# A change to a kernel

A Trainium2 kernel in raw Bass. Each change is traced through the code before it is run; then its result is given, and at the end why.

## The inputs

From the reference program:

~~~python
D_MODEL = 1024
BATCH = 1
SEQ = 2048
DEPTH = 1
N_GROUPS = 5
HEAD_DIM = 64
GROUP_HEADS = 4
GROUP_W = GROUP_HEADS * HEAD_DIM
MIX_W = N_GROUPS * GROUP_W
N_MEM = 256
CHUNK = 128
CONV_K = 4
RWKV_DECAY_RANK = 16
RWKV_A_RANK = 16
EPS = 1e-6
A_COLS = (GROUP_W, GROUP_W, GROUP_W)
B_COLS = (GROUP_W, GROUP_W, GROUP_W, GROUP_HEADS, GROUP_W)
C_COLS = (2 * GROUP_W, GROUP_W, GROUP_HEADS, GROUP_HEADS, GROUP_W, GROUP_W)
D_COLS = (GROUP_W, RWKV_DECAY_RANK, GROUP_W, GROUP_W, RWKV_A_RANK, GROUP_W)
M_COLS = (GROUP_W, GROUP_W)
GROUP_COLS = (sum(A_COLS), sum(B_COLS), sum(C_COLS), sum(D_COLS), sum(M_COLS))
D_W = sum(D_COLS)
IN_COLS = sum(GROUP_COLS)
CTX_LEN = 256
GRID_W = 64
F_WIDTH = D_MODEL // 2
F_GROUPS = 4
F_GROUP_DIM = F_WIDTH // F_GROUPS
NA_WIDTH = D_MODEL - F_WIDTH
NA_HEADS = NA_WIDTH // HEAD_DIM
MIX_WIDTH = F_WIDTH + NA_WIDTH
IN_COLS_2 = 2 * F_WIDTH + 4 * NA_WIDTH
WIN_ROWS_MAX = 8
WIN_COLS = 16
NEG_INF = -1e30
_drawn_inputs = setup_inputs
def setup_inputs(seed=0):
    out = dict(first_inputs(seed))
    for name, value in second_inputs(seed + 1).items():
        if name != "x":
            out[name + "_2"] = value
    return out
def setup_inputs(seed=0):
    import zlib
    import numpy as np
    out = dict(_drawn_inputs(seed))
    spreads = {}
    factors = {'sgu_norm_g': 8.0,
     'sgu_b': 3.372,
     'fox_q_g': 8.0,
     'fox_k_g': 7.627,
     'mlstm_conv_b': 8.0,
     'mlstm_i_b': 200.0,
     'rwkv_w2': 6.821,
     'rwkv_a0': 6.398,
     'rwkv_k_k': 200.0,
     'rwkv_k_a': 2.72,
     'mem_norm_g': 8.0,
     'mem_q_g': 8.0,
     'mem_k_g': 8.0,
     'norm_g_2': 7.07,
     'b_ada_2': 3.529,
     'q_norm_g_2': 8.0,
     'k_norm_g_2': 8.0,
     'rel_bias_2': 47.178}
    for name, (base, spread) in spreads.items():
        noise = np.random.default_rng([zlib.crc32(name.encode()), seed]).standard_normal(out[name].shape)
        drawn = base * np.exp(spread * noise) if base else spread * noise
        out[name] = jnp.asarray(drawn.astype(out[name].dtype))
    for name, factor in factors.items():
        out[name] = (out[name] * factor).astype(out[name].dtype)
    return out
~~~

## The kernel

This version passes the check below. Parts that the changes do not touch are left out, as marked.

~~~python
from contextlib import ExitStack
import numpy as np
import concourse.bass as bass
from concourse import mybir
F32 = mybir.dt.float32
F32R = mybir.dt.float32r
U32 = mybir.dt.uint32
ALU = mybir.AluOpType
ACT = mybir.ActivationFunctionType
AX = mybir.AxisListType
P = 128
T = 2048
NT = T // P
# ... lines 14 to 21 left out
BANK = 512
PASSES = ((0, 0), (0, 1), (1, 0))
class Early:
    def __init__(self, nc, name):
        self.nc, self.name, self.ctx = nc, name, ExitStack()
    def sb(self, name, shape, dt=F32, side="left"):
        return self.ctx.enter_context(self.nc.sbuf_tensor(f"{self.name}_{name}", shape, dt, side=side))
    def ps(self, name, shape, dt=F32):
        return self.ctx.enter_context(self.nc.psum_tensor(f"{self.name}_psum_{name}", shape, dt))
class Phase:
    def __init__(self, nc, name):
        self.nc, self.name, self.ctx, self.memory, self.sems = nc, name, ExitStack(), ExitStack(), []
    def sb(self, name, shape, dt=F32, side="left"):
        return self.memory.enter_context(self.nc.sbuf_tensor(f"{self.name}_{name}", shape, dt, side=side))
    def ps(self, name, shape, dt=F32):
        return self.memory.enter_context(self.nc.psum_tensor(f"{self.name}_psum_{name}", shape, dt))
    def sem(self, name):
        s = self.ctx.enter_context(self.nc.semaphore(f"{self.name}_{name}"))
        self.sems.append(s)
        return s
# ... lines 42 to 54 left out
def along(column, n):
    return column.unsqueeze(2).to_broadcast([column.shape[0], column.shape[1], n])
# ... lines 57 to 82 left out
        sem = self.ph.sem
# ... lines 84 to 110 left out
def tile_pass_1(nc, d, g, begun):
    ph, xt, staging, x_in, w_in = begun.ph, begun.xt, begun.staging, begun.x_in, begun.w_in
    norm_gain, norm_in, STAGES = begun.norm_gain, begun.norm_in, begun.STAGES
    sb, sem = ph.sb, ph.sem
# ... lines 115 to 128 left out
        sb(n, [P, width], side="right") for n, width in (
            ("uv", 2 * GW), ("uv_2", 2 * GW), ("qkm", NQ * HD), ("qkm_2", NQ * HD), ("v_out", GW), ("c_out", 2 * GW),
            ("vn", GW), ("v2", GW), ("mixed", GW), ("y_out", GW), ("qkm2", NQ * HD)))
# ... lines 132 to 160 left out
    with nc.Block() as block:
        @block.sync
        def _(sp):
# ... lines 164 to 184 left out
            bias = bias_rows(sp, d, bias_copied)
# ... lines 186 to 194 left out
            for i in range(NT):
# ... lines 196 to 212 left out
                if i < LAST:
                    for _ in range(BIAS_ROWS):
                        rows_copied = next(bias, rows_copied)
# ... lines 216 to 257 left out
        def _(act):
            def square_x(i):
# ... lines 260 to 262 left out
                nc.scalar.activation(junk[:], xt[:], ACT.Square, scale=DM ** -0.5, accum_out=x_sq[:]).then_inc(x_sq_ready, 1)
# ... lines 264 to 321 left out
        def _(dve):
# ... lines 323 to 330 left out
            def v_norms(i):
# ... lines 332 to 337 left out
                nc.vector.tensor_tensor(heads(v2[:]), heads(v), along(v_rstd[:], HD), ALU.mult)
                dve.drain()
                nc.vector.tensor_tensor(vn[:], v2[:], sgu_gain[:], ALU.mult).then_inc(vn_ready, 1)
            def q_norms(i):
# ... lines 342 to 347 left out
                nc.vector.tensor_tensor(heads(qkm2[:]), heads(qkm[i % 2]), along(q_rstd[:], HD), ALU.mult)
                dve.drain()
                nc.vector.tensor_tensor(qkm[i % 2], qkm2[:], qk_gain[:], ALU.mult).then_inc(qkn_ready, 1)
            def y_outputs(i):
                dve.wait_ge(mix_ready, i + 1)
                nc.vector.tensor_tensor(heads(mixed[:]), heads(p_mix[:, 0:GW]), along(sgu_b[:], HD), ALU.add)
# ... lines 354 to 573 left out
        sb, sem = ph.sb, ph.sem
# ... lines 575 to 611 left out
        at = self.PRODUCTS[i][1] * self.HK
# ... lines 613 to 663 left out
class Gates:
    R, C = 2 * GH, NT
    def __init__(self, ph, nc, d):
        sb, sem = ph.sb, ph.sem
        self.nc, self.d = nc, d
        self.logit, self.i_gate, self.e, self.f_sum, self.a, self.run_max, self.w_inter, self.w_new, self.e_neg_m, self.before = (
            sb(n, [P, P]) for n in ("g_logit", "g_i", "g_e", "g_f_sum", "g_a", "g_run_max", "g_w_inter", "g_w_new", "g_e_neg_m",
                                    "g_before"))
        self.ones, self.fox = sb("g_ones", [P, P]), [sb(f"g_fox{n}", [P, P], F32R) for n in range(2)]
        self.bias, self.i_bias, self.off, self.prev, self.neg_end, self.carry = (
# ... lines 674 to 694 left out
    def load_consts(self, sp):
        sp.dma_start(self.bias[:], self.d["f_bias"]).then_inc(self.const_in, 16)
# ... lines 697 to 718 left out
    def log_sigmoid(self, act):
        act.wait_ge(self.abs_ready, 1)
        self.nc.scalar.activation(self.e[:], self.e[:], ACT.Exp)
        act.drain()
        self.nc.scalar.activation(self.e[:], self.e[:], ACT.Ln, bias=1.0).then_inc(self.ln_ready, 1)
    def exponentials(self, act):
        nc = self.nc
        act.wait_ge(self.args_ready, 1)
        nc.scalar.activation(self.w_inter[:], self.run_max[:], ACT.Exp, scale=-1.0, bias=self.prev[:])
        nc.scalar.activation(self.w_new[:], self.a[:], ACT.Exp, bias=self.neg_end[:])
        nc.scalar.activation(self.e_neg_m[:], self.e_neg_m[:], ACT.Exp, scale=-1.0)
        nc.scalar.activation(self.carry[:], self.carry[:], ACT.Exp)
# ... lines 731 to 741 left out
    def first_part(self, dve):
# ... lines 743 to 745 left out
        nc.vector.tensor_scalar(self.logit[:], self.logit[:], self.bias[:], None, ALU.add)
# ... lines 747 to 784 left out
    sb, sem = ph.sb, ph.sem
# ... lines 786 to 958 left out
class Plan:
    def __init__(self, nh, blocks_of, units_of, lag=None, parts=1):
        self.parts = parts
        self.steps, self.units, self.ends, self.unit_ends = [], [], [], []
        self.nh, self.before = nh, []
# ... lines 964 to 986 left out
        due.sort(key=lambda turn: turn[0:2])
        self.items = [(n, m) for _, _, n, m in due]
        self.before = [[] for _ in range(len(self.steps) + 4)]
        for i, turn in enumerate(due):
            self.before[turn[0]].append(i)
# ... lines 992 to 1000 left out
def interleave(*programs):
    turns = [[next(p, None), p] for p in programs]
    while turns := [t for t in turns if t[0] is not None]:
        turn = min(turns, key=lambda t: t[0])
        turn[0] = next(turn[1], None)
# ... lines 1006 to 1022 left out
def attention(nc, d, g, ph, plan, kT, v, loads, load_head, query_rows, key_rows, key_tops, y_dst, tri=None, key_bias=None, tables=None, fills=(), late_fills=(),
              s_bufs=3, m_bufs=2, o_bufs=2, m_banks=1, sums=None, inverses=None, begun=None, next_pass=None):
    sb, ps, sem = ph.sb, ph.ps, ph.sem
# ... lines 1026 to 1095 left out
    def on_gpsimd(pool):
# ... lines 1097 to 1121 left out
        for n in range(n_groups):
# ... lines 1123 to 1128 left out
            nc.gpsimd.tensor_tensor(diag[n % 2][:], g.ident[:].unsqueeze(1).to_broadcast([P, GROUP, P]),
                                    along(neg[:, n * GROUP:(n + 1) * GROUP], P), ALU.mult).then_inc(diag_ready, 1)
    def on_tensor(pe):
# ... lines 1132 to 1143 left out
        def unit(i):
            h, q, u, pieces, masked = plan.units[plan.items[i][1]]
            await_loads(tops_in, 0, h)
            out = p_m[i % m_bufs]
            await_taken(i - m_bufs)
            for at, k, n in pieces:
                last = nc.tensor.matmul(out[:, at:at + n], query_rows(h % 2, q1[h % 2])[:, u * P:(u + 1) * P],
                                        key_rows(h % 2)[:, k:k + n], start=True, stop=not masked)
            if masked:
                last = nc.tensor.matmul(out[:, at + n - P:at + n], ident[:], tri_q[:], start=False, stop=True)
            last.then_inc(unit_ready, 1)
# ... lines 1155 to 1162 left out
        def scores(s):
            h, q, b, lo, hi, first, _ = plan.steps[s]
            n, cols, out = plan.group(h, q), slice(q * BANK + lo, q * BANK + hi), p_s[s % s_bufs]
# ... lines 1166 to 1179 left out
            nc.tensor.matmul(out[:, lo:hi], kT[h % 2][:, at], q1[h % 2][:, cols], start=True, stop=False)
            if tri and b >= q * GROUP:
                nc.tensor.matmul(out[:, lo:lo + P], ident[:], tri_k[:], start=False, stop=False)
            if key_tops:
                nc.tensor.matmul(out[:, lo:hi], key_tops(h % 2)[:, at], q2[h % 2][:, cols], start=False, stop=True)\
                    .then_inc(s_ready, 1)
            else:
                nc.tensor.matmul(out[:, lo:hi], kT[h % 2][:, at], q2[h % 2][:, cols], start=False, stop=False)
# ... lines 1188 to 1201 left out
        if key_bias:
            key_bias.turn(pe, p_o[0])
        if not tables:
            pe.wait_ge(const_ready, 1)
        for s in range(n_steps + 2):
            yield s
            for i in plan.before[s] if s < len(plan.before) else ():
                if plan.items[i][1] is None:
                    spread(i)
                else:
                    unit(i)
# ... lines 1213 to 1216 left out
    def on_scalar(act):
# ... lines 1218 to 1231 left out
        for s in range(n_steps + 4):
# ... lines 1233 to 1242 left out
            if local_before[s + 1] > local_before[s]:
                act.wait_ge(biased, local_before[s + 1])
                nc.scalar.activation(out, out, ACT.Exp).then_inc(prob_ready, 1)
            else:
# ... lines 1247 to 1249 left out
                nc.scalar.activation(out, p_s[s % s_bufs][:, lo:hi], ACT.Exp,
                                     bias=key_bias.column(h, b) if key_bias else 0.0).then_inc(prob_ready, 1)
# ... lines 1252 to 1308 left out
class KeyBias:
    def __init__(self, ph, g, nc):
        self.nc, self.g = nc, g
        self.rows, self.cols = ph.sb("a_rows", [GH * NT, P]), ph.sb("a_cols", [P, GH * NT])
# ... lines 1313 to 1315 left out
    def turn(self, pe, bank):
        pe.wait_ge(self.rows_in, 16)
        n = GH * NT
        self.nc.tensor.transpose(bank[:, 0:n], self.rows[:], self.g.ident[0:n, 0:n]).then_inc(self.turned, 1)
        pe.wait_ge(self.ready, 1)
    def keep(self, dve, bank):
        dve.wait_ge(self.turned, 1)
        self.nc.vector.tensor_copy(self.cols[:], bank[:, 0:GH * NT]).then_inc(self.ready, 1)
    def column(self, h, b):
        return self.cols[:, h * NT + b:h * NT + b + 1]
# ... lines 1326 to 1329 left out
        sb, sem = self.ph.sb, self.ph.sem
# ... lines 1331 to 1417 left out
GRID_W = 64
# ... lines 1419 to 1434 left out
def side_inputs(nc, d, g):
    ph = Phase(nc, "side")
    sb, ps, sem = ph.sb, ph.ps, ph.sem
# ... lines 1438 to 1460 left out
        sem(n) for n in ("x_sq_ready", "x_rstd_ready", "xs_ready", "xT_ready", "slot_ready"))
    k_ready, v_ready, v_out_ready, k_sq_ready, k_rstd_ready, kn_ready, kT_ready, kT_out_ready = (
        sem(n) for n in ("k_ready", "v_ready", "v_out_ready", "k_sq_ready", "k_rstd_ready", "kn_ready", "kT_ready", "kT_out_ready"))
    v_stored, kT_stored = ([sem(f"{n}{b}") for b in range(2)] for n in ("v_stored", "kT_stored"))
    with nc.Block() as block:
# ... lines 1466 to 1545 left out
        def _(act):
            def square(i):
# ... lines 1548 to 1551 left out
                nc.scalar.activation(xs[i % 2][:], src.xt[:, j, :], ACT.Square, scale=DM ** -0.5, accum_out=x_sq[i][:])\
                    .then_inc(x_sq_ready, 1)
            def fill(i):
# ... lines 1555 to 1562 left out
                scale = mem_scale if src is mem else g.scale_c
                for k in range(KB):
                    nc.scalar.activation(x_slot[i % 2][:, k * P:(k + 1) * P], p_xT[:, k, :], ACT.Identity, scale=scale[:, k:k + 1],
                                         bias=0.0 if src is mem else g.shift_c[:, k:k + 1])
# ... lines 1567 to 1600 left out
        def _(dve):
# ... lines 1602 to 1607 left out
            def dot(n, of, out):
                dve.wait_ge(ada_in[n % ADA_BUFS], 16 * (n // ADA_BUFS + 1))
                dve.drain()
                nc.vector.tensor_tensor_reduce(junk[:], ada_w[n % ADA_BUFS][:], cond[:, of, :], 1.0, 0.0, ALU.mult, ALU.add, out)\
# ... lines 1612 to 1618 left out
            def scales(i, scale, shift):
# ... lines 1620 to 1623 left out
                return nc.vector.scalar_tensor_tensor(scale[:], mod[:, KB:2 * KB, i], 1.0, g_cols[:], ALU.add, ALU.mult)
# ... lines 1625 to 1634 left out
            def k_scaled(i):
                W, gain = tiles[i][0].W, tiles[i][0].gain
                dve.wait_ge(k_rstd_ready, i + 1)
                nc.vector.tensor_tensor(heads(k2[:, 0:W]), heads(kn[i % 2][:, 0:W]), along(k_rstd[:, 0:W // HD], HD), ALU.mult)
# ... lines 1639 to 1726 left out
def bias_rows(sp, d, copied):
    low, high = WIN_C // 2, GRID_W - WIN_C // 2 + 1
    def of_query(q):
        mid, full = d["rel_mid"][:, :, GRID_W - 1 - q:2 * GRID_W - 1 - q], d["rel_bias"]
        if low <= q < high:
            return [(0, GRID_W, mid)]
        if q < low:
            return [(0, WIN_C, full[:, :, WIN_C - 1 - q:2 * WIN_C - 1 - q]), (WIN_C, GRID_W, mid[:, :, WIN_C:])]
        first = GRID_W - WIN_C
        return [(0, first, mid[:, :, 0:first]), (first, GRID_W, full[:, :, first - q + WIN_C - 1:first - q + 2 * WIN_C - 1])]
    def of_key(k):
        mid, full = d["rel_mid_rev"][:, :, GRID_W - 1 - k:2 * GRID_W - 1 - k], d["rel_bias_rev"]
        if k < WIN_C:
            return [(0, low, full[:, :, WIN_C - 1 - k:WIN_C - 1 - k + low]), (low, GRID_W, mid[:, :, low:])]
        if k < GRID_W - WIN_C:
            return [(0, GRID_W, mid)]
        return [(0, high, mid[:, :, 0:high]), (high, GRID_W, full[:, :, high - k + WIN_C - 1:GRID_W - k + WIN_C - 1])]
# ... lines 1744 to 1754 left out
        sb, sem = self.early.sb, self.ph.sem
# ... lines 1756 to 1769 left out
def tile_pass_2(nc, d, g, begun):
    ph, early, MB, BUFFERS = begun.ph, begun.early, begun.MB, begun.BUFFERS
    staging, y, yT, z, yz_in, w_in = begun.staging, begun.y, begun.yT, begun.z, begun.yz_in, begun.w_in
    sb, sem = ph.sb, ph.sem
# ... lines 1774 to 1794 left out
        sem(n) for n in ("yT_ready", "o_ready", "x_sq_ready", "x_rstd_ready", "xs_ready", "xT_ready", "x_filled", "combined_ready",
                         "taken"))
# ... lines 1797 to 1822 left out
    with nc.Block() as block:
# ... lines 1824 to 1948 left out
        def _(act):
# ... lines 1950 to 1952 left out
            def fill(j, b):
# ... lines 1954 to 1956 left out
                for k in range(KB):
                    nc.scalar.activation(slot[b][:, k, :], p_x[:, k, :], ACT.Identity, scale=g.scale_x[:, k:k + 1],
                                         bias=g.shift_x[:, k:k + 1])
                act.drain().then_inc(x_filled, 1)
            def tile(j, b, first, last, second=False):
# ... lines 1962 to 1965 left out
                nc.scalar.activation(xs[:], x[b][:], ACT.Square, scale=DM ** -0.5, accum_out=x_sq[:]).then_inc(x_sq_ready, 1)
# ... lines 1967 to 2069 left out
def feature_pass_2(nc, d, g, ph, fp, of_fourier):
    sb, ps, sem = ph.sb, ph.ps, ph.sem
# ... lines 2072 to 2093 left out
    SETS = [1 if n % 2 else 2 if of == "qk" and n % 4 else 0 for n, (_, _, of) in enumerate(items)]
# ... lines 2095 to 2103 left out
    with nc.Block() as block:
        @block.sync
        def _(sp):
            def store(n):
                half, j, of = items[n]
                columns = slice(half * HT, (half + 1) * HT)
                for b in (1, 0):
                    done = stored[SETS[n]][b]
                    if of == "qk":
# ... lines 2113 to 2117 left out
                    elif of == "v":
# ... lines 2119 to 2122 left out
                    elif of == "in":
# ... lines 2124 to 2202 left out
        def _(act):
# ... lines 2204 to 2222 left out
            def roots(n):
                for b in (1, 0):
                    act.wait_ge(spread_in[b], 16 * (among(n, "qk") + 1))
                    nc.scalar.activation(spread[b][:], spread[b][:], ACT.Sqrt, scale=1.0 / HD, bias=g.eps[:]).then_inc(roots_ready[b], 1)
# ... lines 2227 to 2246 left out
        def _(dve):
            def norm(n, b):
# ... lines 2249 to 2294 left out
            for n in range(LAST + 1):
# ... lines 2296 to 2307 left out
                norm(n - 1, 1)
                norm(n - 1, 0)
# ... lines 2310 to 2325 left out
def fourier(nc, d, g, at_start):
    ph, ch, w4, const_in = at_start.ph, at_start.ch, at_start.w4, at_start.const_in
    sb, ps, sem = ph.sb, ph.ps, ph.sem
# ... lines 2329 to 2346 left out
    turns_raw, turns, scale = sb("turns_raw", [1, P]), sb("turns", [1, P], F32R), sb("scale", [P, 2], F32R)
# ... lines 2348 to 2366 left out
    with nc.Block() as block:
# ... lines 2368 to 2406 left out
        def _(pool):
            nc.gpsimd.memset(u[:, :, T:T + 1], 0.0)
            pool.drain().then_inc(padded, 1)
            nc.gpsimd.memset(raw(scale[:]), (T * P) ** -0.5)
# ... lines 2411 to 2427 left out
        def _(pe):
# ... lines 2429 to 2453 left out
            for i, (parity, b) in enumerate(GROUPS_OUT):
# ... lines 2455 to 2475 left out
                if i == 1:
                    pe.wait_ge(z_low, 4 * NQ_T)
                    for part in range(2):
                        for a in range(NQ_T):
                            nc.tensor.matmul(p_b[7][0:2, :], scale[:], z_parts[part][:, 0, a, :], start=(part == 0 and a == 0), stop=False)
                    for part in range(2):
                        last = nc.tensor.matmul(p_b[7][0:2, :], scale[0:1, :], row_parts[:, part, :], start=False, stop=(part == 1))
# ... lines 2483 to 2608 left out
        sb, sem = self.ph.sb, self.ph.sem
# ... lines 2610 to 2625 left out
        at = slice(part * HD, (part + 1) * HD)
# ... lines 2627 to 2699 left out
        sb, sem = self.ph.sb, self.ph.sem
# ... lines 2701 to 2763 left out
        at = slice(b * HD, (b + 1) * HD)
# ... lines 2765 to 2772 left out
def final_pass(nc, d, g, out_weights, begun):
    ph, y, yT, z, x1, inv, yz_in, x1_in = (begun.ph, begun.y, begun.yT, begun.z, begun.x1, begun.inv, begun.yz_in, begun.x1_in)
    sb, ps, sem = ph.sb, ph.ps, ph.sem
# ... lines 2776 to 2789 left out
    with nc.Block() as block:
# ... lines 2791 to 2817 left out
        def _(pe):
            def turn(j, b, order):
                pe.wait_ge(yz_in[b], 80 * (j + 1))
                for k in range(KB // 2):
                    rows = y[b][:, k * P:(k + 1) * P]
                    if order is g.ident:
                        last = nc.tensor.transpose(p_t[b][:, k, :], rows, order[:])
                    else:
                        last = nc.tensor.matmul(p_t[b][:, k, :], rows, order[:], start=True, stop=True)
                last.then_inc(t_ready[b], 1)
# ... lines 2828 to 2843 left out
            def pair(j, order, order_next, first=False):
                turn(j, 1, order)
                project(j, 0, first)
                turn(j + 1, 0, order_next)
                project(j, 1)
            FIRST_FLIPPED = PAIRS // 2
            turn(0, 0, g.ident)
# ... lines 2851 to 2857 left out
            turn(PAIRS - 1, 1, flip)
# ... lines 2859 to 2924 left out
F_B, F_KK, F_R, F_V, F_RK, F_K = range(6)
NF = 6
NB = GW // P
RANK = 16
DECAY = float(np.exp(-0.5))
CELL = 32
# ... lines 2931 to 2934 left out
class Cells:
# ... lines 2936 to 2940 left out
    def place(self, ph):
        self.low, self.x = (ph.sb(n, [P, N_CELLS // P, CELL, CELL]) for n in ("cells_low", "cells_x"))
        self.less = ph.sb("cells_less", [P, N_CELLS // P, CELL * CELL // 4])
        self.stored, self.low_in, self.x_stored = (ph.sem(f"cells_{n}") for n in ("stored", "low_in", "x_stored"))
        self.x_done = [ph.sem(f"cells_x{a}_done") for a in range(N_CELLS // P)]
    def eliminate(self, queue, engine, a):
# ... lines 2947 to 2953 left out
        for j in range(CELL - 1):
            yield self.FIRST + j / self.STEPS
            shape = [P, CELL - 1 - j, j + 1]
            less = self.less[:, a, 0:(CELL - 1 - j) * (j + 1)].rearrange("p (i k) -> p i k", k=j + 1)
            below = x[:, j + 1:, 0:j + 1]
            queue.drain()
            engine.tensor_tensor(less, low[:, j + 1:, j:j + 1].to_broadcast(shape),
                                 x[:, j:j + 1, 0:j + 1].to_broadcast(shape), ALU.mult)
            queue.drain()
            last = engine.tensor_tensor(below, below, less, ALU.subtract)
# ... lines 2964 to 2967 left out
        for part, at in enumerate(self.STORED_AT):
# ... lines 2969 to 2991 left out
def mlstm(nc, d, g, first, factors):
    sb, ps, sem = first.ph.sb, first.ph.ps, first.ph.sem
    VW = HD + 1
    NB = GW // P
    TURN, LEAD, AFTER = 10, 8, 1
    qk = [first.qk, sb("qk1", [P, 2 * NB, P])]
# ... lines 2998 to 3004 left out
    cols = sb("cols", [P, 4 * GH])
    kw = sb("kw", [P, GW])
    arg, e, sm = sb("arg", [P, GH, P]), sb("e", [P, GH, P]), sb("sm", [P, GH, P])
    state = sb("state", [P, NB, 2 * VW])
# ... lines 3009 to 3015 left out
    p_sums = p_t[:, 0:NB * NT * 2]
# ... lines 3017 to 3019 left out
    names = ("pe_done", "o_used", "pad_ready", "t_ready", "cols_ready", "st_ready", "max_ready", "arg_ready", "e_ready",
             "mask_ready", "sm_ready", "kw_ready", "num_ready", "inter_ready", "state_out", "state_ready", "nd_done",
             "gate_in", "gate_ready", "gate_free", "h_sq_ready", "h_rstd_ready", "h_in", "m_ready", "m_stored", "inter_kept")
    (pe_done, o_used, pad_ready, t_ready, cols_ready, st_ready, max_ready, arg_ready, e_ready, mask_ready, sm_ready,
# ... lines 3024 to 3076 left out
    def on_scalar(act):
# ... lines 3078 to 3080 left out
        nc.scalar.activation(carry[:], p_max[:, :, 0:NT], ACT.Copy, scale=-1.0).then_inc(carry_ready, 1)
        for c in range(NT):
# ... lines 3083 to 3087 left out
            for half in range(2):
                at = slice(half * HD, (half + 1) * HD)
                nc.scalar.activation(k_pad[at, half::2, :], qk[b][at, NB:2 * NB, :], ACT.Copy)
# ... lines 3091 to 3094 left out
            nc.scalar.activation(gate[:], o_in[b][:], ACT.Exp, scale=-1.0).then_inc(gate_in, 1)
            act.drain().then_inc(o_used, 1)
            act.wait_ge(arg_ready, c + 1)
            nc.scalar.activation(e[:], arg[:], ACT.Exp).then_inc(e_ready, 1)
    def on_tensor(pe):
# ... lines 3100 to 3105 left out
        for c in range(NT):
# ... lines 3107 to 3112 left out
            for n in range(NB):
                nc.tensor.transpose(p_t[:, n * P:(n + 1) * P], qk[b][:, NB + n, :], g.ident[:])
# ... lines 3115 to 3121 left out
            pe.wait_ge(arg_ready, c + 1)
            pe.wait_ge(state_ready, c + 1)
            for n in range(NB):
# ... lines 3125 to 3134 left out
            for n in range(NB):
# ... lines 3136 to 3147 left out
        for n in range(NB):
# ... lines 3149 to 3151 left out
            factors.sum_squares(pe, n, p_sums)
    def on_vector(dve):
# ... lines 3154 to 3157 left out
        for c in range(NT):
            yield TURN * c + 1 - LEAD
            dve.wait_ge(t_ready, c + 1)
            nc.vector.tensor_copy(cols[:], p_t[:, GW:GW + 4 * GH])
            dve.drain()
            a, w_inter, w_new, e_neg_m = (cols[:, n * GH:(n + 1) * GH] for n in range(4))
            nc.vector.scalar_tensor_tensor(heads(kw[:]), heads(p_t[:, 0:GW]), HD ** -0.5, along(w_new, HD),
# ... lines 3165 to 3168 left out
            dve.drain().then_inc(arg_ready, 1)
            yield TURN * c + 3 - LEAD
            dve.wait_ge(inter_ready, c + 1)
            nc.vector.tensor_tensor(nd[:], p_inter[:, 0:GH * VW].rearrange("p (h d) -> p h d", d=VW), along(w_inter, VW),
# ... lines 3173 to 3175 left out
            for n in range(NB):
# ... lines 3177 to 3199 left out
            nc.vector.tensor_tensor(heads(h_tmp[:]), nd2[:, :, 0:HD], along(inv[:], HD), ALU.mult)
# ... lines 3201 to 3210 left out
            nc.vector.tensor_tensor(heads(h_tmp[:]), heads(h1[:]), along(h_rstd[:], HD), ALU.mult)
# ... lines 3212 to 3216 left out
        factors.keep_sums(dve, p_sums)
    return on_sync, on_gpsimd, on_tensor, on_scalar, on_vector
class Factors:
    STACK, SECOND = 3 * RANK, 64
    LOW = SECOND + STACK
    def __init__(self, ph, nc, d):
        self.nc, self.d, self.ph = nc, d, ph
        self.mu, self.cols, self.head_sel = (
            ph.sb(n, shape, side="right") for n, shape in (("mu", [self.LOW, 1]), ("cols", [P, NB, 5]), ("head_sel", [P, 2])))
        self.norm_sq, self.norm = (ph.sb(n, [P, NB, NT, 2], side="right") for n in ("norm_sq", "norm"))
        self.up, self.up_parts = ph.sb("up", [self.LOW, GW], side="right"), ph.sb("up_parts", [self.LOW, GW], F32R, side="right")
        self.ahead = ExitStack()
        def right(name, dt=F32):
            return self.ahead.enter_context(nc.sbuf_tensor(f"cells_{name}", [P, T], dt, side="right"))
# ... lines 3231 to 3237 left out
        self.k_in = [ph.sem(f"k{n}_in") for n in range(NB)]
# ... lines 3239 to 3244 left out
    def place(self):
        self.ahead.close()
        self.big = self.ph.sb("big", [P, NF, NB, T], side="right")
        self.to_next = self.ph.sb("to_next", [P, NB, NT], side="right")
# ... lines 3249 to 3257 left out
    def keep_sums(self, dve, sums):
        dve.wait_ge(self.sums_ready, NB)
        self.nc.vector.tensor_scalar(self.norm_sq[:].rearrange("p n c h -> p (n c h)"), sums, 1e-24, None, ALU.max)\
            .then_inc(self.clamped, 1)
    def preparation(self, first):
# ... lines 3263 to 3265 left out
        def on_sync(sp):
# ... lines 3267 to 3272 left out
            sp.dma_start(self.up[:], d["rwkv_up"]).then_inc(self.const_in, 16)
            sp.dma_start(self.cols[:], d["rwkv_cols"]).then_inc(self.cols_in, 16)
            yield first + 4
            for n in range(NB):
                sp.dma_start(self.k[n][:], d["rwkv_T"][GW + n * P:GW + (n + 1) * P, :]).then_inc(self.k_in[n], 16)
        def on_gpsimd(pool):
# ... lines 3279 to 3289 left out
            nc.gpsimd.tensor_copy(self.up_parts[:], self.up[:])
            pool.drain()
            for at in self.blocks((2,)):
                nc.gpsimd.tensor_tensor(self.up_parts[at], self.up[at], self.up_parts[at], ALU.subtract)
# ... lines 3294 to 3296 left out
        def on_scalar(act):
# ... lines 3298 to 3300 left out
            nc.scalar.activation(self.sq[0][:], self.k[0][:], ACT.Square, scale=self.cols[:, 0, 2:3]).then_inc(self.sq_ready, 1)
# ... lines 3302 to 3310 left out
            nc.scalar.activation(self.sq[1][:], self.k[1][:], ACT.Square, scale=self.cols[:, 1, 2:3]).then_inc(self.sq_ready, 1)
# ... lines 3312 to 3314 left out
        def on_vector(dve):
            yield first + 10
            dve.wait_ge(self.low_in, 16 * 7)
            nc.vector.tensor_tensor(low_s[:, 1:T], low[:, 0:T - 1], low[:, 1:T], ALU.subtract)
            nc.vector.tensor_scalar(low_s[:, 0:1], low[:, 0:1], -1.0, None, ALU.mult)
            yield first + 14
            dve.drain()
            nc.vector.scalar_tensor_tensor(low_s, low_s, self.mu[:], low, ALU.mult, ALU.add).then_inc(self.shifted, 1)
            for i, at in enumerate(self.blocks((0,))):
                yield first + 28 + 4 * i
                dve.wait_ge(self.low_high, 1)
                nc.vector.tensor_tensor(self.low_parts[at], self.low_s[at], self.low_parts[at], ALU.subtract)
            dve.drain().then_inc(self.low_ready, 1)
            yield 2 * T
            dve.wait_ge(self.root_ready, 1)
            nc.vector.reciprocal(self.norm[:], self.norm_sq[:])
        return on_sync, on_gpsimd, on_tensor, on_scalar, on_vector
def rwkv_factors(nc, d, g, ph, factors, cells):
    sb, ps, sem = ph.sb, ph.ps, ph.sem
    big, to_next, cols = factors.big, factors.to_next, factors.cols
# ... lines 3335 to 3341 stand in the diff
        sg = until_exps.enter_context(nc.sbuf_tensor("rfac_sg", [P, NB, T], F32))
    cells.place(ph)
    p_w, p_a = ps("w", [P, W]), ps("a", [P, W])
    up, low_parts = factors.up_parts, factors.low_parts
    of_w, of_a = (slice(at, at + factors.STACK) for at in (0, factors.SECOND))
    v_in, r_in = sem("v_in"), [sem(f"r{n}_in") for n in range(NB)]
    consts_ready = sem("consts_ready")
    w_ready, sg_ready, a_ready, a_done, spread_ready, wide_ready, kk_done, b_ready = (
        sem(n) for n in ("w_ready", "sg_ready", "a_ready", "a_done", "spread_ready", "wide_ready", "kk_done", "b_ready"))
    arg_ready, less_ready, exp_ready, scaled, rest_scaled, mid_ready, cells_out, cells_kept = (
        sem(n) for n in ("arg_ready", "less_ready", "exp_ready", "scaled", "rest_scaled", "mid_ready", "cells_out", "cells_kept"))
    def unit(u):
        group, n = divmod(u, NB)
        return n, slice(group * W, (group + 1) * W), slice(group * CHUNKS, (group + 1) * CHUNKS)
    def chunks(ap):
        return ap.rearrange("p (c t) -> p c t", t=P)
    def turn(u):
        return 1.5 * u - 2
    def on_sync(sp):
        yield -20
        for n in range(NB):
            sp.dma_start(big[:, F_R, n, :], d["rwkv_T"][n * P:(n + 1) * P, :]).then_inc(r_in[n], 16)
        yield 2.5
        sp.wait_ge(sg_ready, UNITS)
        sp.wait_ge(a_done, UNITS)
        for n in range(NB):
            sp.dma_start(big[:, F_V, n, :], d["rwkv_T"][2 * GW + n * P:2 * GW + (n + 1) * P, :]).then_inc(v_in, 16)
        yield from cells.transfers(sp, (cells_kept, 2 * UNITS))
        sp.wait_ge(v_in, 16 * NB)
        yield from cells.back_too(sp)
    def on_gpsimd(pool):
        yield -20
        nc.gpsimd.memset(not_first[:], 1.0)
        nc.gpsimd.memset(to_next[:], 1.0)
        pool.drain()
        nc.gpsimd.memset(chunks(not_first[:])[:, :, 0:1], 0.0)
        pool.drain().then_inc(consts_ready, 1)
        tri = spread[0][:].rearrange("p c h d -> p (c h d)").rearrange("p (f t) -> p f t", t=P)
        nc.gpsimd.memset(tri, 1.0)
        pool.drain()
        for first_of, base in ((0, -1), (1, 0)):
            nc.gpsimd.affine_select(out=tri[:, first_of::2, :], in_=tri[:, first_of::2, :], compare_op=ALU.is_ge, fill=0.0,
                                    base=base, pattern=[[0, 2], [1, P]], channel_multiplier=-1)
        pool.drain()
        nc.gpsimd.tensor_copy(factors.keep[:], tri)
        pool.drain()
        def spread_norm(u):
            n, _, at = unit(u)
            if u >= 2:
                pool.wait_ge(wide_ready, u - 1)
            nc.gpsimd.tensor_copy(spread[u % 2][:], norm[:, n, at, :].unsqueeze(3).to_broadcast([P, CHUNKS, 2, HD]))\
                .then_inc(spread_ready, 1)
        def scale(u):
            n, at, _ = unit(u)
            pool.wait_ge(exp_ready, u + 1)
            for f, by in ((F_R, tmp), (F_K, cum)):
                nc.gpsimd.tensor_tensor(big[:, f, n, at], big[:, f, n, at], by[u % 2][:], ALU.mult)
            pool.drain().then_inc(rest_scaled, 1)
        yield -8
        for u in range(2):
            spread_norm(u)
        for u in range(UNITS):
            n, at, _ = unit(u)
            yield turn(u) + 0.3
            pool.wait_ge(kk_done, u + 1)
            nc.gpsimd.tensor_tensor(big[:, F_B, n, at], big[:, F_KK, n, at], big[:, F_B, n, at], ALU.mult).then_inc(b_ready, 1)
            pool.wait_ge(arg_ready, u + 1)
            nc.gpsimd.tensor_tensor(sg[:, n, at], cum[u % 2][:], sg[:, n, at], ALU.subtract).then_inc(less_ready, 1)
            if u + 2 < UNITS:
                spread_norm(u + 2)
            if u:
                scale(u - 1)
        yield turn(UNITS - 1) + 1.6
        scale(UNITS - 1)
        yield from cells.eliminate(pool, nc.gpsimd, 1)
    def on_tensor(pe):
        yield -20
        pe.wait_ge(factors.up_ready, 2)
        pe.wait_ge(factors.low_ready, 1)
        for u in range(UNITS):
            n, at, _ = unit(u)
            if u:
                pe.wait_ge(a_done, u)
            nc.tensor.matmul(p_a[:], up[of_a, n * P:(n + 1) * P], low_parts[of_a, at], start=True, stop=True).then_inc(a_ready, 1)
            if u:
                pe.wait_ge(sg_ready, u)
            nc.tensor.matmul(p_w[:], up[of_w, n * P:(n + 1) * P], low_parts[of_w, at], start=True, stop=True).then_inc(w_ready, 1)
        def widen(u):
# ... lines 3430 to 3432 left out
            else:
                pe.wait_ge(sg_ready, UNITS)
            for c in range(CHUNKS):
                last = nc.tensor.transpose(p_w[:, c * P:(c + 1) * P], spread[u % 2][:, c].rearrange("p h d -> p (h d)"), g.ident[:])
            last.then_inc(wide_ready, 1)
        def cell_products(u, half):
            n, at, _ = unit(u)
            rows = slice(half * HD, (half + 1) * HD)
            if u == 0 and half == 0:
                pe.wait_ge(a_done, UNITS)
# ... lines 3443 to 3445 left out
            for c in range(CHUNKS):
                of_chunk = slice(at.start + c * P, at.start + (c + 1) * P)
                last = nc.tensor.matmul(p_a[:, c * P:(c + 1) * P], big[rows, F_KK, n, of_chunk], big[rows, F_B, n, of_chunk],
                                        start=True, stop=True)
            last.then_inc(cells_out, 1)
        events = sorted([(turn(u) - 0.7, widen, (u,)) for u in range(UNITS)]
                        + [(turn(u) + 2.6 + 0.7 * half, cell_products, (u, half)) for u in range(UNITS) for half in range(2)],
                        key=lambda e: e[0])
        for at, what, args in events:
            yield at
            what(*args)
    def on_scalar(act):
        yield -20
        act.wait_ge(factors.cols_in, 16)
        for u in range(UNITS):
            n, at, _ = unit(u)
            act.wait_ge(a_ready, u + 1)
            nc.scalar.activation(big[:, F_B, n, at], p_a[:], ACT.Sigmoid, bias=cols[:, n, 1:2]).then_inc(a_done, 1)
# ... lines 3464 to 3479 stand in the diff
            act.wait_ge(cells_out, 2 * u + half + 1)
            for b in range(CELLS):
                rows = slice(b * CELL, (b + 1) * CELL)
                dst = cells.diagonal[rows].rearrange("p (c h) j -> p c h j", h=GH)[:, at, 2 * n + half, :]
                nc.scalar.activation(dst, chunks(p_a[rows])[:, :, rows], ACT.Copy)
# ... lines 3485 to 3494 stand in the diff
            what(*args)
        yield from cells.back(act)
    def on_vector(dve):
        def arguments(u):
            n, at, of = unit(u)
            b = u % 2
            k_in, k, r, kk, rk, k_b = factors.k[n][:, at], *(big[:, f, n, at] for f in (F_K, F_R, F_KK, F_RK, F_B))
            if u == 0:
                dve.wait_ge(a_done, UNITS)
                dve.wait_ge(sg_ready, UNITS)
            if u < NB:
                dve.wait_ge(r_in[u], 16)
                dve.wait_ge(factors.cols_in, 16)
                dve.wait_ge(consts_ready, 1)
            nc.vector.tensor_scalar(rk, k_b, 1.0, cols[:, n, 3:4], ALU.subtract, ALU.mult)
            dve.wait_ge(wide_ready, u + 1)
            nc.vector.scalar_tensor_tensor(kk, k_in, cols[:, n, 2:3], p_w[:], ALU.mult, ALU.mult)
            dve.drain().then_inc(kk_done, 1)
            nc.vector.scalar_tensor_tensor(k, rk, 1.0, k_in, ALU.add, ALU.mult)
            if u >= 2:
# ... lines 3515 to 3525 stand in the diff
            kk, k_b = big[:, F_KK, n, at], big[:, F_B, n, at]
            dve.wait_ge(exp_ready, u + 1)
            dve.wait_ge(b_ready, u + 1)
            nc.vector.tensor_tensor(kk, kk, sg[:, n, at], ALU.mult)
            nc.vector.tensor_tensor(k_b, k_b, cum[b][:], ALU.mult)
            nc.vector.tensor_copy(to_next[:, n, of], chunks(tmp[b][:])[:, :, P - 1])
# ... lines 3532 to 3538 stand in the diff
        for at, what, args in events:
            yield at
            what(*args)
        yield from cells.eliminate(dve, nc.vector, 0)
    return on_sync, on_gpsimd, on_tensor, on_scalar, on_vector
def rwkv_chunks(nc, d, g, factors, cells, next_pass):
    ph = Phase(nc, "rwkv")
    sb, ps, sem = ph.sb, ph.ps, ph.sem
    AHEAD = 3
    big, to_next, keep, head_sel = factors.big, factors.to_next, factors.keep, factors.head_sel
    prod = [sb(f"prod{b}", [P, GH, 4, P]) for b in range(AHEAD)]
    x, xT = ([sb(f"{n}{b}", [P, GH, P]) for b in range(AHEAD)] for n in ("x", "xT"))
    xl5, xl6 = sb("xl5", [P, GH, HD]), sb("xl6", [P, GH, P])
    tok, v, bonus = ([sb(f"{n}{b}", shape) for b in range(AHEAD)] for n, shape in
                     (("tok", [P, 2, GW]), ("v", [P, GW]), ("bonus", [P, GH])))
    cells_T = sb("cells_T", [P, NT * GH, CELL])
    state = [sb(f"state{b}", [P, NB, P]) for b in range(2)]
# ... lines 3556 to 3588 left out
    with nc.Block() as block:
# ... lines 3590 to 3609 left out
        def _(pool):
# ... lines 3611 to 3628 left out
            def norm(c):
# ... lines 3630 to 3633 left out
                nc.gpsimd.tensor_tensor(heads(y4[:]), heads(v[c % AHEAD][:]), along(bonus[c % AHEAD][:], HD), ALU.mult)\
# ... lines 3635 to 3641 left out
            for c in range(-2, NT):
                if c + 2 < NT:
                    fill(c + 2)
                if c >= 1:
                    norm(c - 1)
            norm(NT - 1)
        @block.scalar
        def _(act):
            def zero(ap, done):
                blocks = ap.rearrange("p (n t) -> p n t", t=P)
                nc.scalar.activation(blocks, g.ident[:].unsqueeze(1).to_broadcast([P, blocks.shape[1], P]), ACT.Copy, scale=0.0)
# ... lines 3653 to 3672 left out
            def keep_xl5(c):
# ... lines 3674 to 3677 left out
                for a in range(2):
                    nc.scalar.activation(xl5[cell(2 * a + 1), :, cell(a)], out[cell(2 * a + 1), :, cell(a)], ACT.Copy, scale=-1.0)
                act.drain().then_inc(xl5_ready, 1)
            def keep_xl6(c):
# ... lines 3682 to 3684 left out
                nc.scalar.activation(xl6[HD:P, :, 0:HD], each_head(p_xl[HD:P, GW:2 * GW]), ACT.Copy, scale=-1.0)\
# ... lines 3686 to 3689 left out
            for c in range(-2, NT):
# ... lines 3691 to 3695 left out
                if c >= 0:
# ... lines 3697 to 3699 left out
                    nc.scalar.activation(removed[:], p_u[:, GW:2 * GW], ACT.Copy, scale=-1.0).then_inc(removed_ready, 1)
# ... lines 3701 to 3712 left out
        def _(pe):
# ... lines 3714 to 3724 left out
            def turn(c):
                await_bank(pe, c, GH)
                for i, f in enumerate((F_B, F_K)):
                    for n in range(NB):
                        at = i * GW + n * P
                        last = nc.tensor.transpose(bank_of(c, GH)[:, at:at + P], of_chunk(c, n, f), g.ident[:])
                last.then_inc(tok_out, 1)
                await_bank(pe, c, GH + 1)
                out = bank_of(c, GH + 1)
                for n in range(NB):
                    nc.tensor.transpose(out[:, n * P:(n + 1) * P], of_chunk(c, n, F_V), g.ident[:])
                for n in range(NB):
                    last = nc.tensor.matmul(out[:, GW + 2 * n:GW + 2 * n + 2], of_chunk(c, n, F_RK), head_sel[:], start=True, stop=True)
                last.then_inc(v_out, 1)
# ... lines 3739 to 3767 left out
            def through_state(c):
# ... lines 3769 to 3773 left out
                for n in range(NB):
# ... lines 3775 to 3786 left out
            def next_state(c):
                pe.wait_ge(tok_ready, c + 1)
                pe.wait_ge(removed_ready, c + 1)
                for n in range(NB):
# ... lines 3791 to 3795 left out
            def outputs(c):
                if c:
                    pe.wait_ge(y_ready, c)
                for n in range(NB):
# ... lines 3800 to 3806 left out
            for c in range(-2, NT):
# ... lines 3808 to 3822 left out
                if far:
                    turn(c + 2)
# ... lines 3825 to 3831 left out
        def _(dve):
# ... lines 3833 to 3854 left out
            def scale_state(c):
# ... lines 3856 to 3858 left out
                for n in range(NB):
                    for half in range(2):
                        at = slice(half * HD, (half + 1) * HD)
                        nc.vector.tensor_scalar(state[(c + 1) % 2][at, n, at], p_s[at, n * P + half * HD:n * P + (half + 1) * HD],
                                                to_next[at, n, c:c + 1], None, ALU.mult)
                dve.drain().then_inc(state_ready, 1)
            def norm(c):
# ... lines 3866 to 3872 left out
                nc.vector.tensor_tensor(heads(y3[:]), heads(y[c % 2][:]), along(y_rstd[:], HD), ALU.mult)
# ... lines 3874 to 3881 left out
            for c in range(-2, NT):
# ... lines 3883 to 3890 left out
                if c >= 1:
                    norm(c - 1)
# ... lines 3893 to 3899 left out
            norm(NT - 1)
    ph.close()
def rwkv(nc, d, g, ph, factors):
    factors.place()
    cells = Cells(ph, nc, d)
    with_memory = Phase(nc, "mem")
    run_together(nc, rwkv_factors(nc, d, g, with_memory, factors, cells), mem_attention(nc, d, g, with_memory))
    with_memory.close()
    next_pass = SecondPass(nc, d)
    rwkv_chunks(nc, d, g, factors, cells, next_pass)
# ... lines 3910 to 3953 left out
def build(nc, arrays, phases):
    scratch = {n: nc.dram_tensor(f"scratch_{n}", shape, F32, kind="Internal").ap() for n, shape in SCRATCH.items()}
    d, g = {**arrays, **scratch}, OnChip()
    with ExitStack() as ctx:
        def sb(name, shape):
            return ctx.enter_context(nc.sbuf_tensor(name, shape, F32))
# ... lines 3960 to 3963 left out
def all_phases(nc, d, g, sb):
# ... lines 3965 to 3969 left out
    factors = Factors(of_cells, nc, d)
    run_together(nc, fox_attention(nc, d, g, first_causal), mlstm(nc, d, g, first_causal, factors), factors.preparation(100))
    ph.close()
    token_ph, fp = tile_pass_2(nc, d, g, rwkv(nc, d, g, of_cells, factors))
# ... lines 3974 to 3986 left out
    at = {}
# ... lines 3988 to 3991 left out
        at[name] = slice(col, col + width)
# ... lines 3993 to 4075 left out
~~~

## The check

Each version is built for the chip and then run in the instruction-level simulator with its race detector on. The run must end, and the outputs must be finite and agree with the reference within bounds. A version can fail by a data race, a semaphore race, a deadlock, NaN or inf, wrong values, a read of memory that it has not written, or a refusal by the build. The simulator fills memory that was never written with NaN and refuses most reads of bytes that still belong to an earlier tile.

## Change 1, to the kernel above

~~~diff
--- before.py
+++ after.py
@@ -3335,7 +3335,8 @@
     W, UNITS = BANK, NB * (T // BANK)
     CHUNKS = W // P
     not_first = sb("not_first", [P, W])
-    norm, mid = factors.norm, sb("mid", [P, NB, NT])
+    norm = factors.norm
+    mid_up, mid_down = (sb(f"mid_{n}", [P, NB, NT]) for n in ("up", "down"))
     spread = [sb(f"spread{b}", [P, CHUNKS, 2, HD]) for b in range(2)]
     cum, tmp = ([sb(f"{n}{b}", [P, W]) for b in range(2)] for n in ("cum", "tmp"))
     with ExitStack() as until_exps:
@@ -3464,16 +3465,22 @@
             act.wait_ge(w_ready, u + 1)
             nc.scalar.activation(sg[:, n, at], p_w[:], ACT.Sigmoid, bias=cols[:, n, 0:1]).then_inc(sg_ready, 1)
         def exps(u):
-            n, at, _ = unit(u)
+            n, at, of = unit(u)
             b = u % 2
             act.wait_ge(arg_ready, u + 1)
             if u >= 2:
                 act.wait_ge(scaled, u - 1)
                 act.wait_ge(rest_scaled, u - 1)
-            nc.scalar.activation(tmp[b][:], cum[b][:], ACT.Exp, scale=-DECAY)
+            less = chunks(sg[:, n, at])
+            for c in range(CHUNKS):
+                nc.scalar.activation(chunks(tmp[b][:])[:, c], chunks(cum[b][:])[:, c], ACT.Exp, scale=-DECAY,
+                                     bias=mid_up[:, n, of.start + c:of.start + c + 1])
             act.wait_ge(less_ready, u + 1)
-            nc.scalar.activation(sg[:, n, at], sg[:, n, at], ACT.Exp, scale=-DECAY)
-            nc.scalar.activation(cum[b][:], cum[b][:], ACT.Exp, scale=DECAY)
+            for c in range(CHUNKS):
+                nc.scalar.activation(less[:, c], less[:, c], ACT.Exp, scale=-DECAY, bias=mid_up[:, n, of.start + c:of.start + c + 1])
+            for c in range(CHUNKS):
+                nc.scalar.activation(chunks(cum[b][:])[:, c], chunks(cum[b][:])[:, c], ACT.Exp, scale=DECAY,
+                                     bias=mid_down[:, n, of.start + c:of.start + c + 1])
             act.drain().then_inc(exp_ready, 1)
         def keep_cells(u, half):
             n, _, at = unit(u)
@@ -3485,10 +3492,11 @@
             act.drain().then_inc(cells_kept, 1)
         def keep_mid(n):
             act.wait_ge(arg_ready, UNITS - NB + n + 1)
-            nc.scalar.activation(mid[:, n, :], mid[:, n, :], ACT.Exp, scale=-DECAY).then_inc(mid_ready, 1)
+            act.wait_ge(exp_ready, UNITS - NB + n + 1)
+            nc.scalar.activation(mid_down[:, n, :], mid_down[:, n, :], ACT.Exp).then_inc(mid_ready, 1)
         events = sorted([(turn(u) + 0.8, exps, (u,)) for u in range(UNITS)]
                         + [(turn(u) + 2.8 + 0.7 * half, keep_cells, (u, half)) for u in range(UNITS) for half in range(2)]
-                        + [(turn(UNITS - 1) + 1 + 0.1 * n, keep_mid, (n,)) for n in range(NB)],
+                        + [(turn(UNITS - 1) + 1.4 + 0.1 * n, keep_mid, (n,)) for n in range(NB)],
                         key=lambda e: e[0])
         for at, what, args in events:
             yield at
@@ -3515,11 +3523,10 @@
                 dve.wait_ge(rest_scaled, u - 1)
             nc.vector.tensor_tensor_scan(cum[b][:], not_first[:], sg[:, n, at], 0.0, ALU.mult, ALU.add)
             dve.drain()
-            nc.vector.tensor_copy(mid[:, n, of], chunks(cum[b][:])[:, :, P // 2 - 1])
+            nc.vector.tensor_scalar(mid_up[:, n, of], chunks(cum[b][:])[:, :, P // 2 - 1], DECAY, None, ALU.mult)
+            nc.vector.tensor_scalar(mid_down[:, n, of], chunks(cum[b][:])[:, :, P // 2 - 1], -DECAY, None, ALU.mult)
+            dve.drain().then_inc(arg_ready, 1)
             nc.vector.scalar_tensor_tensor(rk, r, cols[:, n, 4:5], k, ALU.mult, ALU.mult)
-            dve.drain()
-            nc.vector.tensor_tensor(chunks(cum[b][:]), chunks(cum[b][:]), along(mid[:, n, of], P), ALU.subtract)\
-                .then_inc(arg_ready, 1)
         def scale(u):
             n, at, of = unit(u)
             b = u % 2
@@ -3532,7 +3539,7 @@
             dve.drain().then_inc(scaled, 1)
         def pass_on(n):
             dve.wait_ge(mid_ready, n + 1)
-            nc.vector.tensor_tensor(to_next[:, n, 0:NT - 1], to_next[:, n, 0:NT - 1], mid[:, n, 1:NT], ALU.mult)
+            nc.vector.tensor_tensor(to_next[:, n, 0:NT - 1], to_next[:, n, 0:NT - 1], mid_down[:, n, 1:NT], ALU.mult)
         events = sorted([(turn(u), arguments, (u,)) for u in range(UNITS)] + [(turn(u) + 1.6, scale, (u,)) for u in range(UNITS)]
                         + [(turn(UNITS - 1) + 2 + 0.1 * n, pass_on, (n,)) for n in range(NB)],
                         key=lambda e: e[0])
~~~

### Trace

1. Hunks, in order.
   - Allocation: `mid` [P, NB, NT] becomes `mid_up` and `mid_down` of the same shape.
   - `exps`: the three wide Exps become 4 per-chunk Exps each, with a [P, 1] bias from `mid_up` or `mid_down`.
   - `keep_mid`: adds a wait on `exp_ready`, works in place on `mid_down`, and its turn moves from +1 to +1.4.
   - `arguments`: two `tensor_scalar` writes replace the copy. The subtraction from `cum` goes. `arg_ready` moves to a drain ahead of the `rk` product.
   - `pass_on`: reads `mid_down`.

2. Sizes. NB = GW // P = 2, W = 512, CHUNKS = 4, UNITS = 2 * 4 = 8. One [P, 2, 16] fp32 tensor is 128 bytes per partition, so growth is 128 bytes. The total cannot be formed from the printed lines.

3. Is the algebra kept? Let m be the scan value at column 63 of a chunk and D = DECAY.
   - Before, `cum` held cum - m, and the Exps took -D(cum - m), -D(cum - m - sg) and D(cum - m).
   - Now `tmp` = exp(-D cum + D m), with `mid_up` = D m.
   - Pool writes `sg` = cum - sg, and the Exp gives exp(-D(cum - sg) + D m).
   - `cum` = exp(D cum - D m), with `mid_down` = -D m.
   - All three match. The sum per chunk is at most 128, so fp32 loses little.

4. Indices. For u = 0, `of` is 0:4 and the biases are columns 0..3 of n = 0. For u = 5, divmod gives group 2, n = 1, columns 8..11. For u = 7 they are group 3, n = 1, columns 12..15. `chunks(...)[:, c]` is [128, 128], and each bias slice is [128, 1] fp32 in SBUF. The Trainium skill (ScalarE: Activation LUTs) allows such a pointer bias, applied as `scale*in + bias`. These operands are legal.

5. Are the bias bytes written before they are read? Both `tensor_scalar` writes precede `dve.drain().then_inc(arg_ready, 1)`, and `exps` begins with `act.wait_ge(arg_ready, u + 1)`. Their source `cum` is read after the `dve.drain()` that follows the scan. Closed.

6. Pool's read of `cum`: `pool.wait_ge(arg_ready, u + 1)` comes before the `sg` subtraction, and ACT overwrites `cum` only after `act.wait_ge(less_ready, u + 1)`. The first ACT Exp and the Pool instruction both only read `cum`. ACT's in-place Exp of `less` also follows that wait. Nothing collides there.

7. Does `keep_mid` destroy a bias still needed? It rewrites all 16 columns of `mid_down[:, n, :]`. For n = 0 it waits `exp_ready` >= 7, and unit 6 is the last with n = 0. For n = 1 it waits for 8. `exp_ready` rises on an ACT drain, so the bias reads are complete. Could the new wait hang? turn(7) = 8.5, `exps(7)` sits at 9.3, and `keep_mid` at 9.9 and 10.0, so ACT waits on increments already ahead of it in its own stream. `pass_on` at 10.5 waits on `mid_ready`. No cycle appears.

8. Is the result of `keep_mid` right? Before it was exp(-D m) by scale, now Exp of -D m. `pass_on` multiplies by columns 1..15, as before.

9. The moved instruction is `scalar_tensor_tensor(rk, r, cols[:, n, 4:5], k, ...)`. Its input `k` is written before the scan, and a drain stands between, so its own input is sound. Formerly a drain followed it before the increment of `arg_ready`. Now it is issued after that increment. Who writes `r` and `k` later? Pool's `scale(u)` does: `big[:, f, n, at]` for F_R and F_K, in place, after only `pool.wait_ge(exp_ready, u + 1)`.

10. First unit: can Pool's `scale(0)` meet `rk` of unit 0? It is issued in Pool's iteration u = 1, after `pool.wait_ge(kk_done, 2)`. The second `kk_done` comes from `dve.drain()` in `arguments(1)`, which stands behind `rk(0)` in the Vector queue. That drain completes the read. Ordered.

11. Middle: `scale(4)` runs in iteration 5 after `kk_done` >= 6, raised by the drain in `arguments(5)`, behind `rk(4)`. Likewise `scale(6)` follows `kk_done` >= 8, behind `rk(6)`. Both close.

12. Last: `scale(7)` is called after the loop, at `turn(UNITS - 1) + 1.6` = 10.1. There is no ninth `kk_done`. Its wait is `exp_ready` >= 8, and that comes from `exps(7)`, which waited for:
   - `arg_ready` >= 8, raised before `rk(7)`;
   - `scaled` >= 6, from Vector `scale(5)` at 5.5 + 1.6 = 7.1, ahead of `arguments(7)` at 8.5;
   - `rest_scaled` >= 6, from Pool;
   - `less_ready` >= 8, from Pool, itself behind `arg_ready` 8.

   None of these follows `rk(7)`.

13. Could another engine's chain supply the edge? The next Vector drain after `rk(7)` is in `scale(6)` at 7 + 1.6 = 8.6, giving `scaled` = 7. `exps(7)` asks only for 6. The tensor work that could depend on 7 is `cell_products(6, 0)` at 9.6, and ACT meets it in `keep_cells(6, 0)` at 9.8, behind `exps(7)` at 9.3. Pool waits on neither. The interleaved `mem_attention` programs might add an edge by chance, but their yields and plan are left out.

14. So `rk(7)` reads F_R and F_K of n = 1, columns 1536..2047, on Vector while Pool may write the same bytes. In time the gap looks wide, since twelve ACT Exps and a drain stand between, but no wait bounds the Vector read. The Trainium skill (the architecture overview) says the engines run in parallel and synchronize only through semaphores.

15. Other effects of the move: Vector `scale(u)` writes F_KK, F_B and `to_next`, none of which `rk` touches. F_RK has no printed reader in this block. `head_sel` products use it in the next phase, and later `scaled` drains cover its write. The removed subtraction left no orphan wait, since its increment moved to the drain.

16. Weighing: values, operands and counts hold. The fault found is the unordered pair in the last unit, Vector's read of F_R/F_K in `rk(7)` against Pool's in-place multiply in `scale(7)`. A detector that goes by ordering should report it first. The doubt is an incidental edge from the left-out attention programs, or a detector that sees only overlap in time. The forecast is a data race.

Verdict before the run: it fails with a data race (chance of passing: 36 in 100).

### Result

The version failed with a data race.

~~~text
RaceCondition: Single-core race (core 0)
WRITE(cells_big) without proper synchronization with prior op READ(cells_big) which is DVE instruction #1036, but this WRITE is only synchronized with DVE instructions through #1035.
Prior Instruction I-12945 : DVE TensorScalarPtr out=[dt.float32@cells_big_set+19968:[[24576, 128], [1, 512]]] in=[dt.float32@cells_big_set+11776:[[24576, 128], [1, 512]], dt.float32@cells_cols_set+9:[[10, 128], [1, 1]], dt.float32@cells_big_set+24064:[[24576, 128], [1, 512]]] op0=AluOpType.mult reverse0=False op1=AluOpType.mult reverse1=False apply_transpose=False is_tensor_scalar_addr=False is_scalar_tensor_tensor=True is_tensor_tensor_scan=False negate_second_output=False 
Current Instruction I-11633 :  PL TensorTensor wait:S[mem_exp_ready]>=8 out=[dt.float32@cells_big_set+11776:[[24576, 128], [1, 512]]] in=[dt.float32@cells_big_set+11776:[[24576, 128], [1, 512]], dt.float32@mem_tmp1_set:[[512, 128], [1, 512]]] op=AluOpType.mult 
~~~

## Trying a fix

Step 12 found it. The write is Pool's `scale(7)`, in place at 11776 (F_R, n = 1, columns 1536 on) after `S[mem_exp_ready]>=8`; the read is `rk(7)`, DVE #1036, one past the synchronized #1035. `arg_ready` must again cover `rk`; that also covers F_K at 24064.

~~~diff
--- before.py
+++ after.py
@@ -3526,6 +3526,6 @@
             nc.vector.tensor_scalar(mid_up[:, n, of], chunks(cum[b][:])[:, :, P // 2 - 1], DECAY, None, ALU.mult)
             nc.vector.tensor_scalar(mid_down[:, n, of], chunks(cum[b][:])[:, :, P // 2 - 1], -DECAY, None, ALU.mult)
+            nc.vector.scalar_tensor_tensor(rk, r, cols[:, n, 4:5], k, ALU.mult, ALU.mult)
             dve.drain().then_inc(arg_ready, 1)
-            nc.vector.scalar_tensor_tensor(rk, r, cols[:, n, 4:5], k, ALU.mult, ALU.mult)
         def scale(u):
             n, at, of = unit(u)
~~~

The drain that raises `arg_ready` now follows `rk`, so `exps(7)` waits for that read, and `scale(7)` follows `exp_ready` >= 8. Both `mid_up` and `mid_down` writes stay ahead of the same drain. The count stays one increment per unit, no allocation changes, and `rk` waits on nothing, so no deadlock is added. The remaining risk is a fault that the first report hid, in the bias reads or in `keep_mid`; steps 5 and 7 hold there. Chance of passing: 93 in 100.

The patched version passed the check.

The pass confirms that one drain behind `rk` closes the pair for unit 7; the patched version was not run on a chip. It cures the fault but orders more than needed: ACT's Exps and Pool's `sg` subtraction also wait for `rk`, which they do not read. It gives up that part of the move and keeps the biases. The try says that `arg_ready` must again cover `rk`, which is stricter than the rule: a wait ahead of `scale(7)` on an increment raised by a Vector drain behind `rk(7)` would order the pair too. The hunks were not tested singly.

## Why change 1 failed

The deciding rule comes from the architecture overview: engines synchronize only through semaphores. An increment on a drain, as here, vouches for the compute instructions ahead of it in its queue and for none behind. In the passing kernel a drain and then the subtraction that carried `arg_ready` both followed `rk`. The order that change 1 lost is equally missing on a chip, though with twelve ACT Exps and a drain between, an actual overwrite of unread data looks unlikely.

The trace in hindsight. The forecast was right. Steps 9 and 12 decided it and hold: step 9 saw `rk` issued after the increment, and step 12 found that "There is no ninth `kk_done`". Step 13's doubt, an incidental edge from the left-out `mem_attention` programs, is settled by the message, which finds no edge that covers the read. Step 16's doubt about a detector that sees only overlap in time is settled too, since ordering was what it judged. Step 15's remark that F_RK has no printed reader in the block is false as worded: `nc.vector.scalar_tensor_tensor(k, rk, 1.0, k_in, ALU.add, ALU.mult)` reads it. That instruction reads the earlier value on the same engine, before the product overwrites it, so the slip does not touch the verdict. The patched version's pass, with only the order of the product and the drain changed, bears out that the bias operands, the counts and the `keep_mid` wait were sound under this check.

To carry over. When a semaphore increment moves ahead of an instruction on its engine, list what that instruction reads and who overwrites it behind that semaphore, and what it writes and who reads or overwrites that. Look for another ordered path for each pair, and test the last loop trip separately, where no next iteration's drain covers the instruction.
